# A change to a kernel

A Trainium2 kernel in Tile. Each change is traced through the code before it is run; then its result is given, and at the end why.

## The inputs

From the reference program:

~~~python
D_MODEL = 1024
BATCH = 1
SEQ = 1024
DEPTH = 2
N_META = 16
Q_BLOCK = 128
ROPE_THETA = 10000.0
EPS = 1e-6
MLA_NOPE_DIM = 128
MLA_ROPE_DIM = 64
MLA_V_DIM = 128
MLA_QK_DIM = MLA_NOPE_DIM + MLA_ROPE_DIM
MLA_HEADS = (D_MODEL // 2) // MLA_V_DIM
MLA_Q_RANK = D_MODEL // 4
MLA_KV_RANK = D_MODEL // 8
DIFF_HEAD_DIM = 64
DIFF_V_DIM = 2 * DIFF_HEAD_DIM
DIFF_HEADS = (D_MODEL // 2) // DIFF_V_DIM
MLA_OUT = MLA_HEADS * MLA_V_DIM
DIFF_OUT = DIFF_HEADS * DIFF_V_DIM
MIX_WIDTH = MLA_OUT + DIFF_OUT
IN_SIZES = (MLA_Q_RANK, MLA_KV_RANK, MLA_ROPE_DIM,
            DIFF_HEADS * 2 * DIFF_HEAD_DIM, DIFF_HEADS * 2 * DIFF_HEAD_DIM, DIFF_OUT)
IN_WIDTH = sum(IN_SIZES)
D_FF = -(-8 * D_MODEL // (3 * 256)) * 256
kernel_name = 'hymba_mla_diffattn_swiglu'
_drawn_inputs = setup_inputs
def setup_inputs(seed: int = 0) -> dict:
    key = jax.random.key(seed)
    ks = jax.random.split(key, 24)
    f32 = jnp.float32
    def w(k, shape, fan_in):
        return jax.random.normal(k, shape, f32) * (fan_in ** -0.5)
    def gain(k, shape):
        return 1.0 + 0.02 * jax.random.normal(k, shape, f32)
    return {
        'x': jax.random.normal(ks[0], (BATCH, SEQ, D_MODEL), f32),
        'meta_tokens': jax.random.normal(ks[1], (N_META, D_MODEL), f32),
        'attn_norm': gain(ks[2], (DEPTH, D_MODEL)),
        'w_in': w(ks[3], (DEPTH, D_MODEL, IN_WIDTH), D_MODEL),
        'mla_q_a_norm': gain(ks[4], (DEPTH, MLA_Q_RANK)),
        'w_q_up': w(ks[5], (DEPTH, MLA_Q_RANK, MLA_HEADS * MLA_QK_DIM), MLA_Q_RANK),
        'mla_kv_a_norm': gain(ks[6], (DEPTH, MLA_KV_RANK)),
        'w_kv_up': w(ks[7], (DEPTH, MLA_KV_RANK, MLA_HEADS * (MLA_NOPE_DIM + MLA_V_DIM)), MLA_KV_RANK),
        'mla_q_norm': gain(ks[8], (DEPTH, MLA_QK_DIM)),
        'mla_k_norm': gain(ks[9], (DEPTH, MLA_QK_DIM)),
        'diff_q_norm': gain(ks[10], (DEPTH, DIFF_HEAD_DIM)),
        'diff_k_norm': gain(ks[11], (DEPTH, DIFF_HEAD_DIM)),
        'lambda_q1': 0.1 * jax.random.normal(ks[12], (DEPTH, DIFF_HEAD_DIM), f32),
        'lambda_k1': 0.1 * jax.random.normal(ks[13], (DEPTH, DIFF_HEAD_DIM), f32),
        'lambda_q2': 0.1 * jax.random.normal(ks[14], (DEPTH, DIFF_HEAD_DIM), f32),
        'lambda_k2': 0.1 * jax.random.normal(ks[15], (DEPTH, DIFF_HEAD_DIM), f32),
        'diff_subln': gain(ks[16], (DEPTH, DIFF_V_DIM)),
        'w_o': w(ks[17], (DEPTH, MIX_WIDTH, D_MODEL), MIX_WIDTH),
        'ffn_norm': gain(ks[18], (DEPTH, D_MODEL)),
        'w_gate_up': w(ks[19], (DEPTH, D_MODEL, 2 * D_FF), D_MODEL),
        'w_down': w(ks[20], (DEPTH, D_FF, D_MODEL), D_FF),
    }
def setup_inputs(seed=0):
    import zlib
    import numpy as np
    out = dict(_drawn_inputs(seed))
    spreads = {}
    factors = {'mla_q_a_norm': 8.0,
     'mla_kv_a_norm': 8.0,
     'mla_q_norm': 8.0,
     'mla_k_norm': 8.0,
     'diff_q_norm': 3.907,
     'diff_k_norm': 4.256,
     'diff_subln': 3.709,
     'ffn_norm': 3.155}
    for name, (base, spread) in spreads.items():
        noise = np.random.default_rng([zlib.crc32(name.encode()), seed]).standard_normal(out[name].shape)
        drawn = base * np.exp(spread * noise) if base else spread * noise
        out[name] = __import__('jax').numpy.asarray(drawn.astype(out[name].dtype))
    for name, factor in factors.items():
        out[name] = (out[name] * factor).astype(out[name].dtype)
    return out
~~~

## The kernel

This version passes the check below. Parts that the changes do not touch are left out, as marked.

~~~python
import math
from contextlib import ExitStack
import concourse.bass as bass
import concourse.tile as tile
from concourse import mybir
from concourse._compat import with_exitstack
F32 = mybir.dt.float32
F32R = mybir.dt.float32r
BF16 = mybir.dt.bfloat16
I32 = mybir.dt.int32
AF = mybir.ActivationFunctionType
ALU = mybir.AluOpType
AX = mybir.AxisListType
PSUM = bass.MemoryType.PSUM
P = 128
D = 1024
NC = D // P
DEPTH = 2
SEQ = 1024
NMETA = 16
T = SEQ + NMETA
# ... lines 22 to 24 left out
HD = 64
NOPE = 128
QRANK = 256
KVRANK = 128
# ... lines 29 to 39 left out
WB = 7
CHAIN = -1000
RAWB = 3
# ... lines 43 to 55 left out
DRB = 4
# ... lines 57 to 64 left out
LATE = 3000
# ... lines 66 to 156 left out
class PoolW:
    def __init__(self, rec, cm, name, bufs):
        self.rec, self.cm, self.name, self.bufs = rec, cm, name, bufs
# ... lines 160 to 164 left out
    def tile(self, shape, dtype, tag=None, name=None, bufs=None):
        return self.rec.tile(self.pool, self.name, self.bufs, shape, dtype, tag=tag, name=name, bufs=bufs)
class Recorder:
# ... lines 168 to 173 left out
        self.ops, self.tiles, self.bias = [], {}, 0
# ... lines 175 to 178 left out
    def engine(self, eng):
        rec = self
# ... lines 181 to 184 left out
    def tile(self, pool, pname, pbufs, shape, dtype, tag=None, name=None, bufs=None):
        kw = {"name": name}
        if tag is not None:
            kw["tag"] = tag
        if bufs is not None:
            kw["bufs"] = bufs
        t = pool.tile(shape, dtype, **kw)
        key = (pname, tag or name)
        self.tiles[t.tensor.name] = {"key": key, "bufs": bufs or pbufs, "acc": [], "seq": None, "psum": bass.MemoryType.PSUM in str(t.space).upper()}
        return t
# ... lines 195 to 239 left out
    def cost(eng, name, outs, ins, kw):
# ... lines 241 to 254 left out
        if eng == "scalar":
# ... lines 256 to 258 left out
            c += 93 * sum(1 for k in ("bias", "scale") if hasattr(kw.get(k), "ap"))
# ... lines 260 to 262 left out
        if eng == "vector":
# ... lines 264 to 268 left out
            ptr = sum(1 for a in ins[1:] if name.startswith(("tensor_scalar", "scalar_tensor")) and a.shape[-1] == 1)
            return 62 + (0.52 if fast else 1.04) * n + 68 * min(ptr, 1), 150
        if eng == "gpsimd":
# ... lines 272 to 275 left out
            if name == "tensor_scalar":
                return 150 + 0.84 * n + (93 if ins[1:] and ins[1].shape[-1] == 1 else 0), 150
# ... lines 278 to 280 left out
    def transfer(args, kw):
        o = kw["out"] if "out" in kw else args[0]
        b = 1
        for s in o.shape:
            b *= s
        return b * 4 / (360.0 if o.shape[-1] >= 128 else 180.0 if o.shape[-1] >= 64 else 90.0 if o.shape[-1] >= 32 else 9.0)
    def plan(self, bias):
# ... lines 288 to 290 left out
        for nm, t in self.tiles.items():
            if t.get("all"):
                if t["seq"] is None:
                    by_tag.setdefault(t["key"], []).append(nm)
                else:
                    held[t["key"]] = held.get(t["key"], 0) + 1
        seq = {nm: k for q in by_tag.values() for k, nm in enumerate(q)}
# ... lines 298 to 301 left out
        prio = [o.prio + bias.get(o.cls, 0) for o in ops]
# ... lines 303 to 306 left out
        free, port = dict(self.free), dict(self.port)
        dma_free, load = self.dma_free, self.load
        order, got = [], set()
        def try_alloc(i):
            for nm in ops[i].allocs:
# ... lines 312 to 319 left out
                ready[i] = max(ready[i], st["free"].pop(0))
# ... lines 321 to 333 left out
        for i, o in enumerate(ops):
# ... lines 335 to 337 left out
        while done < len(ops):
# ... lines 339 to 371 left out
            order.append((t, o, end, lat0))
# ... lines 373 to 381 left out
            for nm, n in o.names:
                u = users.get(nm)
                if u:
                    u[1] = max(u[1], end + lat0)
                    u[0] -= n
                    if u[0] == 0:
                        k = self.tiles[nm]["key"]
                        if k in state:
                            state[k]["free"].append(u[1])
                            kick(k)
        return max(free.values()), order, (free, port, dma_free, load)
    def flush(self):
        for o in self.ops:
            for p in o.preds.values():
                p.succ.append(o)
            two = {"tensor", "scalar"} <= {p.eng for p in o.preds.values()}
            o.pre = {"vector": 100 if two else 25, "scalar": 40, "gpsimd": 15, "tensor": 40 if o.name == "transpose" else 0}.get(o.eng, 0)
# ... lines 399 to 418 left out
def trunk_kernel(ctx: ExitStack, tc: tile.TileContext, x, meta_tokens, attn_norm, w_in, qa_norm, w_q_up,
                 kva_norm, w_kv_up, mq_norm, mk_norm, dq_norm, dk_norm, lq1, lk1, lq2, lk2, subln, w_o,
                 ffn_norm, w_gu, w_down, rope, out):
    nc = tc.nc
    rec = Recorder(nc, lambda a: isinstance(a, bass.AP))
    A, V, G, PE = rec.engine("scalar"), rec.engine("vector"), rec.engine("gpsimd"), rec.engine("tensor")
    dma = rec.engine("sync").dma_start
    def pool(name, bufs=1, space=None, side=None):
# ... lines 427 to 431 left out
        return PoolW(rec, tc.tile_pool(name=name, bufs=bufs, **kw), name, bufs)
# ... lines 433 to 436 left out
    G.affine_select(out=maskf, in_=maskf, pattern=[[-1, P]], compare_op=ALU.not_equal, fill=1.0,
                    base=0, channel_multiplier=1)
    identr = const.tile([P, P], F32R, name="ident")
    G.tensor_copy(identr, maskf)
    ident = r32(identr)
# ... lines 442 to 444 left out
    G.affine_select(out=maskf, in_=maskf, pattern=[[-1, P]], compare_op=ALU.is_ge, fill=NEG,
                    base=0, channel_multiplier=1)
    maskb = const.tile([P, P], BF16, name="maskb")
    G.tensor_copy(maskb, maskf)
    ones = const.tile([P, 2], F32, name="ones")
    G.memset(ones, 1.0)
    def col(name, src, n):
        t = const.tile([P, n], F32, name=name)
        dma(out=t, in_=src.rearrange("(c p) -> p c", p=P))
        return t
    def acopy(o, i, scale=None):
        if scale is None:
            A.activation(o, i, AF.Copy)
        else:
            A.activation(o, i, AF.Copy, scale=scale)
    def split(hi, lo, src, scale=None, eng=A):
        if eng is G:
            G.tensor_scalar(hi, src, scale, 1.0, ALU.mult, ALU.mult)
        else:
            acopy(hi, src, scale)
        if scale is None:
            V.tensor_sub(lo, src, r32(hi))
        else:
            V.scalar_tensor_tensor(lo, src, scale, r32(hi), ALU.mult, ALU.subtract)
    def rsqrt(pl, y, m, n, eng=None, tag="rs"):
        eng = eng or V
        t = pl.tile([P, n], F32, tag=tag + "t", name=tag + "t")[:m.shape[0]]
# ... lines 472 to 482 left out
    def rsqrt_exp(pl, y, m, n, eng, tag="rs"):
        t = pl.tile([P, n], F32, tag=tag + "t", name=tag + "t")[:m.shape[0]]
        A.activation(t, m, AF.Ln)
        A.activation(y, t, AF.Exp, scale=-0.5)
# ... lines 487 to 490 left out
    def mm3(*sums):
        n = len(sums[0][1])
        for k in range(n):
            for ps, terms in sums:
                ah, al, bh, bl = terms[k]
                PE.matmul(ps, lhsT=ah, rhs=bh, start=k == 0, stop=False)
                PE.matmul(ps, lhsT=ah, rhs=bl, start=False, stop=False)
                PE.matmul(ps, lhsT=al, rhs=bh, start=False, stop=k == n - 1)
    def mm3_high(ps, terms):
        n = len(terms)
        for k, (ah, al, bh, bl) in enumerate(terms):
            PE.matmul(ps, lhsT=ah, rhs=bh, start=k == 0, stop=False)
            PE.matmul(ps, lhsT=al, rhs=bh, start=False, stop=False)
        for k, (ah, al, bh, bl) in enumerate(terms):
            PE.matmul(ps, lhsT=ah, rhs=bl, start=False, stop=k == n - 1)
    def mm_meta(ps, mt, w, cols):
        wh, wl = w
        for c in range(NC):
            for k in ((0, 1) if c < NC - 1 else (1, 0)):
                if k == 0:
                    PE.matmul(ps[0:48, cols], lhsT=mt[:, c], rhs=wh[c][:, cols], start=c == 0, stop=c == NC - 1)
                else:
                    PE.matmul(ps[0:NMETA, cols], lhsT=mt[:, c, 0:NMETA], rhs=wl[c][:, cols], start=False, stop=False)
    def meta_sum(o, ps, cols):
        if cols.start:
            G.memset(o[:NMETA, 0:cols.start], 0.0)
# ... lines 517 to 549 stand in the diff
        ssc = lp.tile([P, NT, 3], F32, name=f"ssc{l}")
        for t in (rh, rh2, ssh, ssc):
            G.memset(t, 1.0)
# ... lines 553 to 559 stand in the diff
            V.tensor_scalar_add(nlam_all[:, l:l + 1], nlam_all[:, l:l + 1], -(0.8 - 0.6 * math.exp(-0.3 * l)))
    spill = ctx.enter_context(pool("spill", space=bass.MemoryType.DRAM))
    hsctx = ctx.enter_context(ExitStack())
    hsp = hsctx.enter_context(pool("hs0", side="left"))
    xh = hsp.tile([P, NC, T], F32R, name="hh")
    xl = hsp.tile([P, NC, T], F32R, name="hl")
    hh, hT = [xh[:, c] for c in range(NC)], [xl[:, c] for c in range(NC)]
    def first_weights(l, hd, c):
        return w_in[l, c * P:(c + 1) * P, QRANK + KVRANK + HD:QRANK + KVRANK + HD + 1536].rearrange(
            "p (i n) -> p i n", i=3)[:, :, hd * P:(hd + 1) * P]
    odp = ctx.enter_context(pool("od", bufs=4, side="right"))
    w_next, norm_next = {}, []
    def input_norm(pl, pc, tl, acc, nx):
        for t in tl:
            t0, m = tok(t)
            PE.matmul(pc[:m, t:t + 1], lhsT=acc[:, t0:t0 + m], rhs=ones[:, 0:1], start=True, stop=True)
        a_, b_ = tl[0], tl[-1] + 1
        ss, r_ = nx["ssh"], nx["rh"][:, a_:b_]
        if a_ == 0:
            V.tensor_scalar(ss[:NMETA, 0:1], pc[:NMETA, 0:1], 1.0 / D, EPS, ALU.mult, ALU.add)
        f_ = max(a_, 1)
        V.tensor_scalar(ss[:, f_:b_], pc[:, f_:b_], 1.0 / D, EPS, ALU.mult, ALU.add)
        rsqrt(pl, r_, ss[:, a_:b_], b_ - a_, tag="rn")
        V.tensor_mul(nx["rh2"][:, a_:b_], r_, r_)
    for l in range(DEPTH):
        last = l == DEPTH - 1
        g_attn, g_ffn, g_qa, g_kva, g_qk, g_sub, nlam, rh, rh2, ssh, ssc = (lps[l][k] for k in (
            "g_attn", "g_ffn", "g_qa", "g_kva", "g_qk", "g_sub", "nlam", "rh", "rh2", "ssh", "ssc"))
# ... lines 588 to 591 left out
        def rope_tables(pl, srcs, load=dma, gbias=0):
            cg = pl.tile([P, NT, 2, HD], F32, name="cg")
            sg = pl.tile([P, NT, 2, HD], F32, name="sg")
# ... lines 595 to 597 left out
            for i, src in enumerate(srcs):
                gb = pl.tile([P, 1, HD], F32, name=f"gb{i}")
                rec.bias += gbias
                dma(out=gb[:, 0, :], in_=src.partition_broadcast(P))
                rec.bias -= gbias
                V.tensor_mul(cg[:, :, i, :], cg[:, :, 1, :], gb[:, 0:1, :].to_broadcast([P, NT, HD]))
                V.tensor_mul(sg[:, :, i, :], sg[:, :, 1, :], gb[:, 0:1, :].to_broadcast([P, NT, HD]))
            return cg, sg
        def psum(cx, nm, s, x_, t, v, k_=0):
            return [cx.enter_context(pool(f"{nm}{k}{l}", bufs=n, space=PSUM)) for k, n in
                    (("psS", s), ("psX", x_), ("psT", t), ("psV", v)) + ((("psK", k_),) if k_ else ())]
        wk = {}
# ... lines 610 to 617 left out
        def scores(pi, nm, score_mms, sc, nmaps):
            c0, cn, tiles = PAIRS[pi]
            pp = wk["p"]
            probs = []
            rzs = wk["small"].tile([P, 3, 2], F32, tag="rz", name="rz", bufs=4)
            if nmaps == 2 and tiles[0] == 0:
                G.memset(rzs[:, 0], 1.0)
            for t in tiles:
                if t == 0 and last:
                    continue
                t0, rows = tok(t)
                nk = t0 + rows
# ... lines 630 to 638 left out
                zz = wk["small"].tile([P, 2, 3], F32, tag="zz", name="zz", bufs=4)
                for m in range(nmaps):
                    pm = pp.tile([P, T], F32, tag="pm", name=f"pm{nm}")
                    nb = wk["small"].tile([P, 4], F32, tag="nb", name="nb", bufs=4)
                    ex = []
                    for ti, (k0, n) in enumerate(cuts):
                        s = psS.tile([P, 512], F32, tag="s", name=f"s{nm}")
                        nn = 192 if 16 < n < 192 else n
                        mms = score_mms(m, qo, rows, k0, nn)
                        diag = k0 + n == nk
                        for i, (a_, b_) in enumerate(mms):
                            if nn == 16:
                                a_, b_ = r32(a_), r32(b_)
                            PE.matmul(s[:rows, 0:nn], lhsT=a_, rhs=b_, start=i == 0, stop=(not diag) and i == len(mms) - 1)
                        if diag:
                            PE.matmul(s[:rows, n - rows:n], lhsT=identb[:rows, :rows], rhs=maskb[:rows, :rows],
                                      start=False, stop=True)
                        V.tensor_reduce(nb[:rows, ti:ti + 1], s[:rows, 0:n], AX.X, ALU.max, negate=True)
                        ex.append((ti, k0, n, s))
                    nc_ = len(cuts)
                    if nc_ > 2:
                        V.tensor_reduce(nb[:rows, 0:1], nb[:rows, 0:nc_ - 1], AX.X, ALU.min)
                    if nc_ > 1:
                        V.scalar_tensor_tensor(nb[:rows, 3:4], nb[:rows, 0:1], nb[:rows, nc_ - 1:nc_], sc(m, t)[:rows], ALU.min, ALU.mult)
                    else:
                        V.tensor_mul(nb[:rows, 3:4], nb[:rows, 0:1], sc(m, t)[:rows])
                    for (ti, k0, n, s) in ex:
                        A.activation(pm[:rows, k0:k0 + n], s[:rows, 0:n], AF.Exp, bias=nb[:rows, 3:4],
                                     scale=sc(m, t)[:rows], accum_out=zz[:rows, m, ti:ti + 1])
                    probs.append((t, rows, qo, nk, m, pm))
                if len(cuts) > 1:
                    zs = wk["small"].tile([P, 2], F32, tag="zs", name="zs", bufs=4)
                    V.tensor_reduce(zs[:rows, 0:nmaps], zz[:rows, 0:nmaps, 0:len(cuts)], AX.X, ALU.add)
                    zs = zs[:rows, 0:nmaps]
                else:
                    zs = zz[:rows, 0:nmaps, 0]
                rz = rzs[:rows, t - tiles[0], 0:nmaps]
                V.reciprocal(rz, zs)
                if nmaps == 1:
                    pm = probs[-1][5]
                    G.tensor_scalar(pm[:rows, 0:nk], pm[:rows, 0:nk], rz, 1.0, ALU.mult, ALU.mult)
                else:
                    p0, p1 = probs[-2][5], probs[-1][5]
                    cf = wk["small"].tile([P, 1], F32, tag="cf", name="cf", bufs=2)
                    V.scalar_tensor_tensor(cf[:rows], zs[:, 0:1], nlam[:rows], rz[:, 1:2], ALU.mult, ALU.mult)
                    V.scalar_tensor_tensor(p0[:rows, 0:nk], p1[:rows, 0:nk], cf[:rows, 0:1], p0[:rows, 0:nk], ALU.mult, ALU.add)
                    probs.pop()
            return (probs, rzs) if nmaps == 2 else probs
        def values(pi, nm, probs, vt, token_major):
            c0 = PAIRS[pi][0]
            po = psV.tile([P, 512], F32, tag="v", name=f"po{nm}")
            for i, (t, rows, qo, nk, m, pm) in enumerate(probs):
                blocks = [(0, NMETA, 0)] + [(NMETA + P * b, P, b + 1) for b in range(t)]
                for g in range(0, t + 1, 4):
                    grp = blocks[g:g + 4]
                    pst = psT.tile([P, 512], F32, tag="t", name=f"pt{nm}")
                    ph = wk["pt"].tile([P, 512], F32, tag="ph", name=f"ph{nm}")
                    w = min(nk, P)
                    for gi, (k0, kn, vi) in enumerate(grp):
                        PE.transpose(pst[:w, gi * rows:gi * rows + rows], pm[:rows, k0:k0 + w], ident[:rows, :rows])
                    acopy(ph[:w, 0:len(grp) * rows], pst[:w, 0:len(grp) * rows])
                    for gi, (k0, kn, vi) in enumerate(grp):
                        p_ = ph[:w, gi * rows:gi * rows + rows]
                        if token_major:
                            PE.matmul(po[:rows, i * P:i * P + P], lhsT=p_, rhs=vt[:w, vi, :], start=vi == 0, stop=vi == t)
                        else:
                            PE.matmul(po[:, qo:qo + rows], lhsT=vt[:w, vi, :], rhs=p_, start=vi == 0, stop=vi == t)
            return po
        def compressed_norms(pl, pi, eng):
# ... lines 708 to 710 left out
            V.tensor_mul(sp, sp, rh2[:, ts_, None].to_broadcast([P, nt, 3]))
            m3 = pl.tile([P, 3, 3], F32, tag="m3", name="m3")[:, 0:nt]
            V.tensor_scalar(m3[:, :, 0:1], sp[:, :, 0:1], 1.0 / QRANK, EPS, ALU.mult, ALU.add)
            V.tensor_scalar(m3[:, :, 1:3], sp[:, :, 1:3], 1.0 / KVRANK, EPS, ALU.mult, ALU.add)
            rsqrt(pl, fp.rearrange("p a b -> p (a b)"), m3.rearrange("p a b -> p (a b)"), nt * 3, eng, tag="rc")
            eng.tensor_mul(fp, fp, rh[:, ts_, None].to_broadcast([P, nt, 3]))
            eng.tensor_mul(fc2[:, ts_], fp, fp)
        def early(k, wt, xt, raw_tile):
            for cs in (slice(0, 512), slice(512, D)):
                raw = raw_tile()
                dma(out=raw, in_=w_o[l, (HEADS + k) * P:(HEADS + k + 1) * P, cs])
                split(wt[0][:, cs], wt[1][:, cs], raw)
            split(xt[0][:, base:], xt[1][:, base:], oTd[k][:, base:])
        def early_out(wt, xt, pp, tag, cols, add):
            for c in cols:
                cs = slice(c * P, (c + 1) * P)
                for s0, n in DCH:
                    ps = pp.tile([P, 512], F32, tag=tag, name="pe")[:, 0:n]
                    mm3((ps, [(wt[0][:, cs], wt[1][:, cs], xt[0][:, s0:s0 + n], xt[1][:, s0:s0 + n])]))
                    add(c, h[:, c, s0:s0 + n], ps)
        rec.nc.scalar.preload_act_table_set("natural_log_exp_and_others")
        with ExitStack() as dctx:
            psS, psX, psT, psV, *psK = psum(dctx, "d", *DPS)
            wk["p"] = dctx.enter_context(pool(f"dp{l}", bufs=6, side="right"))
            wk["pt"] = dctx.enter_context(pool(f"dpt{l}", bufs=2, side="right"))
            wk["small"] = dctx.enter_context(pool(f"dsm{l}", bufs=3, side="right"))
# ... lines 737 to 739 left out
            xp = dctx.enter_context(pool(f"dx{l}", bufs=2, side="right"))
            wp = dctx.enter_context(pool(f"dw{l}", side="right"))
            sm = wk["small"]
            scr = hpool.tile([P, NC * T], F32R, tag="h", name="scr")
# ... lines 744 to 750 left out
            AW = QRANK + KVRANK + HD
            mt = tp.tile([P, NC, 48], F32R, name="mt")
            def meta_parts():
                for c in range(NC):
                    A.activation(mt[:, c, 0:NMETA], r32(hh[c])[:, 0:NMETA], AF.Copy)
                    V.tensor_copy(mt[:, c, NMETA:].rearrange("p (k n) -> p k n", k=2),
                                  r32(hT[c])[:, None, 0:NMETA].to_broadcast([P, 2, NMETA]))
            cdr = spill.tile([P, 2, 3, T], F32, name=f"c{l}")
            hds = spill.tile([P, NC, T], F32, name=f"hs{l}")
            def residual(c):
                for a_, b_ in ((0, 400), (400, 784), (784, T)):
                    a_ = max(a_, base)
                    hs = wp.tile([P, AW], F32, tag="raw", name="hsum", bufs=DRB)[:, 0:b_ - a_]
                    G.tensor_add(hs, r32(hh[c])[:, a_:b_], r32(hT[c])[:, a_:b_])
                    dma(out=hds[:, c, a_:b_], in_=hs)
            def x_load(t):
                t0, n = tok(t)
                sx = sm.tile([P, 3], F32, tag="sx", name="sx")
                xt = wk["p"].tile([P, T], F32, tag="pm", name="xt")
                dma(out=xt[:n, 0:D], in_=meta_tokens if t == 0 else x[0, t0 - NMETA:t0 - NMETA + n, :])
                if t in SQP:
                    q0, q1 = [wk["pt"].tile([P, 512], F32, tag="ph", name="sqx") for _ in range(2)]
# ... lines 773 to 777 left out
                for i, (a_, b_) in enumerate(() if t in SQP else ((0, 3), (3, 6), (6, 8))):
                    w = (b_ - a_) * P
                    junk = xp.tile([P, AW], F32, tag="xs", name="junk", bufs=3)
                    A.activation(junk[:n, 0:w], xt[:n, a_ * P:b_ * P], AF.Square, accum_out=sx[:n, i:i + 1])
                for a_, b_ in ((0, 4), (4, 8)):
                    pt = psS.tile([P, 512], F32, tag="s", name="px0").rearrange("p (k n) -> p k n", n=P)
                    for k in range(4):
                        PE.transpose(pt[:, k, :n], xt[:n, (a_ + k) * P:(a_ + k + 1) * P], ident[:n, :n])
# ... lines 786 to 788 left out
            def a_proj(pi):
                if pi == 0:
                    wcur["w"] = wh, wl = [], []
                    rec.bias = WBIAS
                    for c in range(NC):
                        raw = wp.tile([P, AW], F32, tag="raw", name="rawa", bufs=DRB)
                        dma(out=raw, in_=w_in[l, c * P:(c + 1) * P, 0:AW])
                        a_ = scr[:, c * AW:(c + 1) * AW]
                        b_ = scr[:, (8 + c) * AW:(9 + c) * AW]
                        split(a_, b_, raw, g_attn[:, c:c + 1])
                        wh.append(a_)
                        wl.append(b_)
                    rec.bias = 0
# ... lines 802 to 805 left out
                for t in tiles:
                    t0, n = tok(t)
                    px = psX.tile([P, 512], F32, tag="x", name="pa")
                    cx = xp.tile([P, AW], F32, tag="xs", name="cx", bufs=3)
                    if t == 0:
                        cols = slice(QRANK if last else 0, AW)
                        mm_meta(px, mt, (wh, wl), cols)
                        meta_sum(cx, px, cols)
                    else:
                        mm3((px[:n, 0:AW], [(hh[c][:, t0:t0 + n], hT[c][:, t0:t0 + n], wh[c], wl[c]) for c in range(NC)]))
                        acopy(cx[:n], px[:n, 0:AW])
                    G.tensor_copy(kr[:n, t, :], cx[:n, QRANK + KVRANK:AW])
                    sq = xp.tile([P, 256], F32, tag="sq", name="sqc")
                    for i, (a_, b_) in enumerate(((0, QRANK), (QRANK, QRANK + KVRANK), (QRANK + KVRANK, AW))):
                        A.activation(sq[:n, 0:b_ - a_], cx[:n, a_:b_], AF.Square, accum_out=ssc[:n, t, i:i + 1])
                    pt = psX.tile([P, 512], F32, tag="x", name="pct")
                    p3 = pt[:, 0:384].rearrange("p (c n) -> p c n", c=3)
                    for c in range(3):
                        PE.transpose(p3[:, c, :n], cx[:n, c * P:(c + 1) * P], ident[:n, :n])
                    cu = xp.tile([P, AW], F32R, tag="xs", name="cu", bufs=3)[:, 0:384].rearrange("p (c n) -> p c n", c=3)
                    split(cu[:, :, :n], cv[:, :, t0 - c0:t0 - c0 + n], p3[:, :, :n])
                    A.dma_start(out=cdr[:, 0, :, t0:t0 + n], in_=r32(cu[:, :, :n]))
                (G.dma_start, dma, A.dma_start)[CVQ[pi]](out=cdr[:, 1, :, c0:c0 + cn], in_=r32(cv[:, :, 0:cn]))
                if pi < FCP:
                    compressed_norms(sm, pi, G)
            def d_weights(hd):
                wcur["w"] = wh, wl = [], []
                rec.bias = WBIAS
                for c in range(NC):
                    if l > 0 and hd == 0 and c in w_next:
# ... lines 836 to 842 stand in the diff
                    a_ = scr[:, c * 384:(c + 1) * 384]
                    b_ = scr[:, (8 + c) * 384:(9 + c) * 384]
                    split(a_, b_, raw, g_attn[:, c:c + 1], G if l == 0 and hd == 0 and c in WPOOL else A)
                    wh.append(a_)
                    wl.append(b_)
                rec.bias = 0
            def d_proj(unit, _):
                hd, pi = unit
                if hd == HEADS:
                    return a_proj(pi)
                if pi == 0:
                    if hd > 0:
                        d_weights(hd)
                    for c in HC[hd]:
                        residual(c)
                    wcur["v"] = kp.tile([P, NT, P], F32, tag="vt", name="vt", bufs=2)
                    G.memset(wcur["v"][:, 0, :], 0.0)
                (wh, wl), vt, kt = wcur["w"], wcur["v"], kts[hd % 2]
                c0, cn, tiles = PAIRS[pi]
                nt = len(tiles)
                ss = sm.tile([P, 3, 4], F32, tag=f"ss{nt}", name="ss")
                rs = sm.tile([P, 3, 4], F32, tag="rs", name="rs")
                ys = []
                if nt == 3:
                    G.memset(ss, 1.0)
                pxs = {}
                for grp in ((tiles,) if pi == 3 else [(t,) for t in (tiles[-2:] + tiles[:-2] if pi == 0 and hd in TORD[l] else tiles)]):
                    sums = []
                    for t in grp:
                        t0, n = tok(t)
                        first = l > 0 and hd == 0 and pi == 1
# ... lines 874 to 877 left out
                        sums.append((pxs[t][:n, 0:384], [(hh[c][:, t0:t0 + n], hT[c][:, t0:t0 + n], wh[c], wl[c])
                                                         for c in range(NC)]))
                    if hd == 0 and pi < 2:
# ... lines 881 to 884 left out
                for ti, t in enumerate(tiles):
                    t0, n = tok(t)
                    px = pxs[t]
                    xs = xp.tile([P, AW], F32, tag="xs", name="xs", bufs=3)
                    if t == 0:
                        meta_sum(xs, px, slice(P if last else 0, 384))
                    else:
                        acopy(xs[:n, 0:256], px[:n, 0:256])
                    acopy(vt[:n, t, :], (xs if t == 0 else px)[:n, 256:384], rh[:n, t:t + 1])
                    sq = xp.tile([P, 256], F32, tag="sq", name="sq")
                    A.activation(sq[:n, 0:256], xs[:n, 0:256], AF.Square)
                    V.tensor_reduce(ss[:n, ti, :], sq[:n, 0:256].rearrange("p (m d) -> p m d", d=HD), AX.X, ALU.add)
                    y = xp.tile([P, 2, 2, HD], F32, tag="y", name="y", bufs=3)
                    w = xp.tile([P, 2, 2, HD], F32, tag="w", name="w")
                    x4 = xs[:n, 0:256].rearrange("p (i m d) -> p i m d", i=2, m=2)
                    V.tensor_mul(y[:n], x4, cg[:n, t, :, None, :].to_broadcast([n, 2, 2, HD]))
                    V.tensor_mul(w[:n], x4, sg[:n, t, :, None, :].to_broadcast([n, 2, 2, HD]))
                    G.tensor_add(y[:n, :, :, 0:32], y[:n, :, :, 0:32], w[:n, :, :, 32:64])
                    G.tensor_add(y[:n, :, :, 32:64], y[:n, :, :, 32:64], w[:n, :, :, 0:32])
                    ys.append(y)
                r2b = rh2[:, tiles[0]:tiles[0] + nt, None].to_broadcast([P, nt, 4])
                r1b = rh[:, tiles[0]:tiles[0] + nt, None].to_broadcast([P, nt, 4])
                V.scalar_tensor_tensor(ss[:, 0:nt], ss[:, 0:nt], 1.0 / HD, r2b, ALU.mult, ALU.mult)
# ... lines 908 to 913 left out
                for ti, t in enumerate(tiles):
                    t0, n = tok(t)
                    PE.transpose(pq[:, t0 - c0:t0 - c0 + n], ys[ti][:n, 0].rearrange("p m d -> p (m d)"), ident[:n, :n])
# ... lines 917 to 927 left out
                for ti, t in enumerate(tiles):
                    t0, n = tok(t)
                    V.tensor_mul(ys[ti][:n, 1], ys[ti][:n, 1], rs[:n, ti, 2:4, None].to_broadcast([n, 2, HD]))
                    PE.transpose(pk[:, t0 - c0:t0 - c0 + n], ys[ti][:n, 1].rearrange("p m d -> p (m d)"), ident[:n, :n])
# ... lines 932 to 936 left out
                def score_mms(m, qo, rows, k0, n, qt=qt, ql=ql, kt=kt):
                    return [(q_[:, m, qo:qo + rows], kt[:, m, k0:k0 + n]) for q_ in (qt, ql)]
# ... lines 939 to 947 left out
            def d_values(unit, st):
                hd, pi = unit
                if hd == HEADS:
                    return
                c0, cn, tiles = PAIRS[pi]
                probs, rz = st[0]
                f0 = probs[0][0] - tiles[0]
                tiles = [p[0] for p in probs]
                nt = len(tiles)
                po = values(pi, "d", probs, st[1], True).rearrange("p (i n) -> p i n", n=P)
                so = sm.tile([P, 3], F32, tag=f"so{nt}", name="so")
                ro = sm.tile([P, 3], F32, tag="ro", name="ro")
                ot = xp.tile([P, 3, P], F32, tag="ot", name="ot", bufs=1)
                if nt == 3:
                    G.memset(so, 1.0)
                for i, t in enumerate(tiles):
                    n = tok(t)[1]
                    sqo = xp.tile([P, P], F32, tag="sqo", name="sqo", bufs=2)
                    A.activation(sqo[:n], po[:n, i], AF.Square, scale=rz[:n, f0 + i, 0:1], accum_out=so[:n, i:i + 1])
                V.tensor_scalar(so[:, 0:nt], so[:, 0:nt], 1.0 / P, EPS, ALU.mult, ALU.add)
                rsqrt_exp(sm, ro[:, 0:nt], so[:, 0:nt], nt, G, tag="ro")
                G.tensor_mul(ro[:, 0:nt], ro[:, 0:nt], rz[:, f0:f0 + nt, 0])
                if nt == 3:
                    V.tensor_scalar_mul(ot[:NMETA, 0], po[:NMETA, 0], ro[:NMETA, 0:1])
                f_ = nt - 2
                V.tensor_mul(ot[:, f_:nt], po[:, f_:nt], ro[:, f_:nt, None].to_broadcast([P, 2, P]))
                pt = psV.tile([P, 512], F32, tag="v", name="pot")
                q0 = tok(tiles[0])[0]
                for i, t in enumerate(tiles):
                    t0, n = tok(t)
# ... lines 978 to 983 stand in the diff
                        x_load(t)
                    s_ = slice(tl[0], tl[-1] + 1)
                    V.tensor_scalar(ssh[:, s_], ssh[:, s_], 1.0 / D, EPS, ALU.mult, ALU.add)
                    rsqrt(sm, rh[:, s_], ssh[:, s_], len(tl))
                    V.tensor_mul(rh2[:, s_], rh[:, s_], rh[:, s_])
# ... lines 989 to 994 stand in the diff
                d_weights(0)
                norm_next.pop()(sm, psV.tile([P, 512], F32, tag="v", name="pc"))
            rec.bias = TLB if l == 0 else 0
            cg, sg = rope_tables(tp, (dq_norm[l], dk_norm[l]))
            rec.bias = 0
            pipeline([(hd, pi) for hd in range(HEADS + 1) for pi in range(4)], (d_proj, d_scores, d_values), DAH, DOR)
            rec.bias = EBIAS[0]
            h = hpool.tile([P, NC, T], F32, tag="h", name="h")
            eraw = wk["p"].tile([P, T], F32, tag="pm", name="eraw")
            raws = [eraw[:, 0:512], eraw[:, 512:D]]
            ewt, ext = [[wk["p"].tile([P, T], F32R, tag="pm", name=nm) for _ in range(2)] for nm in ("ewt", "ext")]
            early(0, ewt, ext, lambda: raws.pop(0))
            def add(c, o, ps):
                if c in E0V:
                    V.tensor_copy(o, ps)
                else:
                    acopy(o, ps)
            early_out(ewt, ext, psS, "s", range(NC - 1, -1, -1), add)
            rec.bias = 0
            rec.flush()
        hsctx.close()
        with ExitStack() as mctx:
            psS, psX, psT, psV, *psK = psum(mctx, "m", *MPS)
            omp = octx.enter_context(pool(f"om{l}", bufs=4, side="right"))
            oTm = [omp.tile([P, T], F32, tag="o", name=f"oTm{k}") for k in range(HEADS)]
            oT = oTm + oTd
            xp = mctx.enter_context(pool(f"mx{l}", bufs=2, side="right"))
            wp = mctx.enter_context(pool(f"mw{l}", bufs=2, side="right"))
            tp = mctx.enter_context(pool(f"mtab{l}", side="right"))
            wk["small"] = mctx.enter_context(pool(f"msm{l}", bufs=3, side="right"))
            wk["p"] = mctx.enter_context(pool(f"mp{l}", bufs=4, side="right"))
            qp = mctx.enter_context(pool(f"mq{l}", bufs=2, side="right"))
            wk["pt"] = mctx.enter_context(pool(f"mpt{l}", bufs=2, side="right"))
# ... lines 1028 to 1031 left out
            for c0, c1 in ((0, 272), (272, 528), (528, T)):
                dma(out=r32(chl)[:, :, :, c0:c1], in_=cdr[:, :, :, c0:c1])
                if c0 == 0:
                    cg, sg = rope_tables(tp, (mq_norm[l, NOPE:NOPE + HD], mk_norm[l, NOPE:NOPE + HD]), dma, GBB)
            for pi in range(FCP, 4):
                rec.bias = FCB
                compressed_norms(wk["small"], pi, V)
                rec.bias = 0
            sm = wk["small"]
            QW = NOPE + HD
            def m_weights(hd):
                rq = wp.tile([P, 2, QW], F32, tag="rq", name="rq", bufs=1)
                dma(out=rq, in_=w_q_up[l, :, hd * QW:(hd + 1) * QW].rearrange("(c p) n -> p c n", p=P))
                rkv = wp.tile([P, 2 * P], F32, tag="rkv", name="rkv", bufs=1)
                dma(out=rkv, in_=w_kv_up[l, :, hd * 256:(hd + 1) * 256])
                qh = wp.tile([P, 2, QW], F32R, tag="qh", name="qh")
                ql = wp.tile([P, 2, QW], F32R, tag="ql", name="ql")
                for c in range(2):
                    split(qh[:, c], ql[:, c], rq[:, c], g_qa[:, c:c + 1])
                kvh = wp.tile([P, 256], F32R, tag="kvh", name="kvh")
                kvl = wp.tile([P, 256], F32R, tag="kvl", name="kvl")
                split(kvh, kvl, rkv, g_kva[:, 0:1])
                wcur["w"] = qh, ql, kvh, kvl
            def m_proj(unit, _):
                hd, pi = unit
                if hd in RH:
                    k = 4 * RH.index(hd) + pi
                    for c in range(k * NC // (4 * len(RH)), (k + 1) * NC // (4 * len(RH))):
                        residual_add(c)
                if pi == 0:
                    if hd > 0:
                        m_weights(hd)
# ... lines 1064 to 1075 left out
                for ti, t in enumerate(tiles):
# ... lines 1077 to 1082 left out
                    xs = xp.tile([P, 512], F32, tag="xs", name="mxs", bufs=6)
                    if t == 0 and last:
                        G.memset(xs[:n, 0:QW], 0.0)
                    else:
                        acopy(xs[:n, 0:QW], px[:n, 0:QW])
                    acopy(xs[:n, 256:512], px[:n, 256:512])
                    V.tensor_scalar_mul(vt[:n, t, :], xs[:n, 384:512], fkv)
                    sq = xp.tile([P, QW], F32, tag="sq", name="msq")
                    A.activation(sq[:n], xs[:n, 0:QW], AF.Square, accum_out=ss[:n, ti, 0:1])
                    A.activation(sq[:n, 0:NOPE], xs[:n, 256:384], AF.Square, accum_out=ss[:n, ti, 1:2])
                    y = xp.tile([P, 256], F32, tag="y", name="my", bufs=4)
                    w = xp.tile([P, HD], F32, tag="w", name="mw")
                    xr = xs[:n, NOPE:QW]
# ... lines 1096 to 1099 left out
                    ys.append((y, xs))
                if hd == 0:
                    rec.bias = KRB
                    k_rope(pi)
                    rec.bias = 0
# ... lines 1105 to 1117 left out
                for ti, t in enumerate(tiles):
                    t0, n = tok(t)
                    PE.transpose(pq[:, t0 - c0:t0 - c0 + n], ys[ti][1][:n, 0:128], ident[:n, :n])
                split(qt[:, 0, 0:cn], qt[:, 1, 0:cn], pq[:, 0:cn], g_qk[:, 0:1])
                pk = (psK[0] if psK else psT).tile([P, 512], F32, tag="k" if psK else "t", name="mpk")
                for ti, t in enumerate(tiles):
# ... lines 1124 to 1126 left out
                    PE.transpose(pk[:, t0 - c0:t0 - c0 + n], ys[ti][0][:n, 128:256], ident[:n, :n])
                split(kt[:, 0, c0:c0 + cn], kt[:, 1, c0:c0 + cn], pk[:, 0:cn])
                pr_ = (psK[0] if psK else psT).tile([P, 512], F32, tag="k" if psK else "t", name="mpr")
                for ti, t in enumerate(tiles):
                    t0, n = tok(t)
                    PE.transpose(pr_[:, t0 - c0:t0 - c0 + n], ys[ti][0][:n, 0:128], ident[:n, :n])
# ... lines 1133 to 1139 left out
                def score_mms(m, qo, rows, k0, n, qt=qt, kt=kt):
                    q_ = [qt[:, i, qo:qo + rows] for i in range(4)]
# ... lines 1142 to 1147 left out
            def early_add(m):
                def add(c, o, ps):
                    if c % 4 < m:
                        et = cp_.tile([P, 512], F32, tag="et", name="et", bufs=ETB)[:, 0:ps.shape[-1]]
# ... lines 1152 to 1158 left out
            early(1, *e1, lambda: cp_.tile([P, 512], F32, tag="et", name="raw", bufs=ETB))
            def residual_add(c):
                for s0, n in DCH:
                    et = cp_.tile([P, 512], F32, tag="et", name="hr", bufs=ETB)[:, 0:n]
                    dma(out=et, in_=hds[:, c, s0:s0 + n])
                    G.tensor_add(h[:, c, s0:s0 + n], h[:, c, s0:s0 + n], et)
            def k_rope(pi):
                tl = PAIRS[pi][2]
                ts_, nt = slice(tl[0], tl[-1] + 1), len(tl)
                w = xp.tile([P, 2, 3, HD], F32, tag="wr", name="wr", bufs=1)[:, :, 0:nt]
# ... lines 1169 to 1173 left out
            def m_scores(unit, st):
                if unit == (0, 0):
                    rec.bias = EBIAS[1]
                    early_out(*e1, psS, "s", range(NC), early_add(2))
                    rec.bias = 0
# ... lines 1179 to 1184 left out
            pipeline([(hd, pi) for hd in range(HEADS) for pi in range(4)], (m_proj, m_scores, m_values), MAH, MOR)
            ews = cp_.tile([P, 6, T], F32R, tag="ch", name="ews")
            ewt, ext = [ews[:, 0], ews[:, 1]], [ews[:, 2], ews[:, 3]]
            rec.bias = EBIAS[2]
            early(2, ewt, ext, lambda: cp_.tile([P, 512], F32, tag="et", name="raw", bufs=ETB))
            rec.bias = EBIAS[3]
            early_out(ewt, ext, psX, "x", range(NC), early_add(1))
            rec.bias = 0
            rec.flush()
# ... lines 1194 to 1201 left out
        hsp = hsctx.enter_context(pool(f"hs{l + 1}", bufs=NC, side="left"))
        adr = spill.tile([P, NJ // 2 - 2, 7, HN], F32, name=f"a{l}")
        adp = spill.tile([P, 4, T], F32, name=f"ap{l}")
        hdr = spill.tile([P, NC, T], F32, name=f"h{l}")
        with ExitStack() as fctx:
            wp = fctx.enter_context(pool(f"fw{l}", bufs=WB, side="right"))
# ... lines 1208 to 1215 left out
            def halves(nm):
                t = {k: hsp.tile([P, T], F32R, tag=nm, name=f"{nm}{k}") for k in sorted(range(NC), key=lambda k: k - 4 in EARLY)}
                return [t[k] for k in range(NC)]
            def raw_tile(src, nm, nb=4):
                raw = wp.tile([P, T], F32, tag="raw", name=nm, bufs=RAWB)[:, 0:256 * nb].rearrange("p (c n) -> p c n", c=nb)
                dma(out=raw, in_=src.rearrange("(c p) n -> p c n", p=P))
                return raw
            def operand(src):
                nb = src.shape[1]
                hi = wp.tile([P, 4, P], F32R, tag="wh", name="wh")[:, 0:nb]
                lo = wp.tile([P, 4, P], F32R, tag="wl", name="wl")[:, 0:nb]
                split(hi, lo, src)
                return hi, lo
            def product(ps, n, w, b, s0, first, stop=True, more=False):
                kw = dict(skip_group_check=True) if more else {}
                wh, wl = w
                for c in range(len(b)):
                    bh, bl = (x[:, s0:s0 + n] for x in b[c])
                    PE.matmul(ps, lhsT=wh[:, c], rhs=bh, start=first and c == 0, stop=False, **kw)
                    PE.matmul(ps, lhsT=wh[:, c], rhs=bl, start=False, stop=False, **kw)
                    PE.matmul(ps, lhsT=wl[:, c], rhs=bh, start=False, stop=stop and c == len(b) - 1, **kw)
# ... lines 1237 to 1240 left out
            def squares(acc, src, n, first):
                if first:
                    A.activation(acc, src, AF.Square)
                else:
                    sq = tp.tile([P, UW], F32, tag="s1", name="sqf")
                    A.activation(sq[:, 0:n], src, AF.Square)
# ... lines 1247 to 1249 left out
            hn = [None] * NC
# ... lines 1251 to 1281 left out
            def combos(ck):
# ... lines 1283 to 1290 left out
                xs = [(r32(hn[c]), r32(hn[c + 4])) for c in range(4)]
# ... lines 1292 to 1465 left out
            places = [(omp, "o")] * 2 + [(hsp, "nh"), (hsp, "nl")] * NC + [(odp, "o")] * 4 + [(omp, "o")] * 2
            count = [0]
            def place(nm):
                pl, tag = places[count[0] % len(places)]
                count[0] += 1
                return pl.tile([P, T], F32R, tag=tag, name=nm)
# ... lines 1472 to 1487 left out
                        rb = wp.tile([P, T], F32, tag="raw", name="rb", bufs=RAWB)[:, 0:1024].rearrange("p (j n) -> p j n", j=2)
                        dma(out=rb, in_=w_down[l, r0 + 4 * P:r0 + 6 * P, 256 * p:256 * p + 512].rearrange("(j p) n -> p j n", p=P))
                    rd = wp.tile([P, T], F32, tag="raw", name="rd2", bufs=RAWB)[:, 0:1024].rearrange("p (q j n) -> p q j n", q=2, j=2)
# ... lines 1491 to 1569 left out
            for j0 in (0, NJ - 2):
# ... lines 1571 to 1577 left out
                    ra = wp.tile([P, T], F32, tag="raw", name="ra", bufs=RAWB)
# ... lines 1579 to 1585 left out
                        rd = wp.tile([P, T], F32, tag="raw", name="rd", bufs=RAWB)[:, 0:D].rearrange("p (j n) -> p j n", j=2)
# ... lines 1587 to 1595 left out
                if final and not last:
                    for c in range(WN):
                        w2 = odp.tile([P, T], F32R, tag="o", name="wnext")
                        raw = wp.tile([P, T], F32, tag="raw", name="rawn", bufs=RAWB)[:, 0:384]
# ... lines 1600 to 1655 left out
def kernel(**inputs):
# ... lines 1657 to 1664 left out
    for name, arr in feeds:
        a = _np.ascontiguousarray(arr)
        arrays[f"in_{name}_dram"] = a
        args.append(nc.dram_tensor(f"in_{name}_dram", a.shape, _mybir.dt.from_np(a.dtype), kind="ExternalInput").ap())
    for i, (shape, dtype) in enumerate(_OUTS):
        dt = _mybir.dt.from_np(_np.dtype(dtype))
        args.append(nc.dram_tensor(f"out_{i}_dram", shape, dt, kind="ExternalOutput").ap())
# ... lines 1672 to 1677 left out
~~~

## The check

Each version is built for the chip and then run in the instruction-level simulator with its race detector on. The run must end, and the outputs must be finite and agree with the reference within bounds. A version can fail by a data race, a semaphore race, a deadlock, NaN or inf, wrong values, a read of memory that it has not written, or a refusal by the build. The simulator fills memory that was never written with NaN and refuses most reads of bytes that still belong to an earlier tile. Tile gives a tile its slot at its first write; tiles of one tag take their slots in the order in which the code first writes them, while other ready work may be reordered; a deadlock over slots is found when the kernel is built. The race detector takes semaphore waits and drains, with what follows from them, as order. Queue order serves between TensorE's matmuls and transposes, except in the row-tile case below; on another engine it does not order a compute instruction's write after an earlier compute instruction's read, whatever the distance. It also counts as data races, when nothing orders them, two engines on one PSUM bank and 32-partition quadrant, reads included; two matmuls from different row tiles of one tiling mode into one bank and quadrant; and two Pool instructions in which different Q7 cores both read or both write the same 16 partitions, the cores being counted from each operand's start partition. A wait on an engine's compute instruction covers its earlier compute instructions. Most reads of SBUF or PSUM bytes last written under another tensor's name are refused, padding included.

## Change 1, to the kernel above

~~~diff
--- before.py
+++ after.py
@@ -517,33 +517,49 @@
         acopy(o[:NMETA, cols], ps[0:NMETA, cols])
         V.tensor_add(o[:NMETA, cols], o[:NMETA, cols], ps[32:32 + NMETA, cols])
     lp = ctx.enter_context(pool("layers", side="left"))
-    def gain(name, src, n, late=True):
-        t = lp.tile([P, DEPTH, n], F32, name=name)
-        rec.bias = LATE if late else 0
-        dma(out=t, in_=src.rearrange("l (c p) -> p l c", p=P))
+    GAINS = (("g_ffn", ffn_norm), ("g_qa", qa_norm), ("g_kva", kva_norm), ("g_sub", subln), ("g_k", mk_norm[:, 0:NOPE]),
+             ("g_qk", mq_norm[:, 0:NOPE]))
+    gs, places, row = {"g_attn": lp.tile([P, DEPTH, NC], F32, name="g_attn")}, [], 0
+    gall = lp.tile([P, DEPTH * (NC + 6) + 4 * DEPTH], F32, name="gains")
+    for name, src in GAINS:
+        n = DEPTH * src.shape[1] // P
+        gs[name] = gall[:, row:row + n].rearrange("p (l n) -> p l n", l=DEPTH)
+        places.append((row, n, src.rearrange("l (c p) -> (l c) p", p=P)))
+        row += n
+    lamv = gall[:HD, row:row + 4 * DEPTH].rearrange("p (k l) -> p l k", k=4)
+    g_k = gs.pop("g_k")
+    lams = lp.tile([P, DEPTH, 2], F32, name="lams")
+    lam4 = lp.tile([HD, DEPTH, 2], F32, name="lam4")
+    nlam_all = lp.tile([P, DEPTH], F32, name="nlam")
+    def first_gains(pl, pp):
+        rows = pl.tile([P, 448], F32, tag="xs", name="grow", bufs=3)[:DEPTH * NC, 0:P]
+        dma(out=rows, in_=attn_norm.rearrange("l (c p) -> (l c) p", p=P))
+        pg = pp.tile([P, 512], F32, tag="v", name="pga")[:, 0:DEPTH * NC]
+        PE.transpose(pg, rows, ident[:DEPTH * NC, :DEPTH * NC])
+        V.tensor_copy(gs["g_attn"].rearrange("p l c -> p (l c)"), pg)
+    def other_gains(pl, pp):
+        rec.bias = LATE
+        n_ = row + 4 * DEPTH
+        rows = pl.tile([P, 448], F32, tag="xs", name="grow2", bufs=3)[:n_, 0:P]
+        G.memset(rows, 0.0)
+        for r, n, src in places:
+            A.dma_start(out=rows[r:r + n], in_=src)
+        for k, src in enumerate((lq1, lk1, lq2, lk2)):
+            A.dma_start(out=rows[row + k * DEPTH:row + (k + 1) * DEPTH, 0:HD], in_=src)
+        pg = pp.tile([P, 512], F32, tag="v", name="pgo")[:, 0:n_]
+        PE.transpose(pg, rows, ident[:n_, :n_])
+        V.tensor_copy(gall, pg)
+        V.tensor_mul(gs["g_qk"], gs["g_qk"], g_k)
+        for l in range(DEPTH):
+            V.tensor_scalar_mul(gs["g_sub"][:, l], gs["g_sub"][:, l], 0.2 + 0.6 * math.exp(-0.3 * l))
+        V.tensor_mul(lam4, lamv[:, :, 0::2], lamv[:, :, 1::2])
         rec.bias = 0
-        return t
-    gs = dict(g_attn=gain("g_attn", attn_norm, NC, False), g_ffn=gain("g_ffn", ffn_norm, NC), g_qa=gain("g_qa", qa_norm, 2),
-              g_kva=gain("g_kva", kva_norm, 1), g_sub=gain("g_sub", subln, 1))
-    g_k = gain("g_k", mk_norm[:, 0:NOPE], 1)
-    gs["g_qk"] = gain("g_qk", mq_norm[:, 0:NOPE], 1)
-    V.tensor_mul(gs["g_qk"], gs["g_qk"], g_k)
-    lams = lp.tile([P, DEPTH, 2], F32, name="lams")
-    lam4 = lp.tile([HD, DEPTH, 4], F32, name="lam4")
-    nlam_all = lp.tile([P, DEPTH], F32, name="nlam")
-    rec.bias = LATE
-    for k, src in enumerate((lq1, lk1, lq2, lk2)):
-        dma(out=lam4[:, :, k], in_=src.rearrange("l d -> d l"))
-    rec.bias = 0
-    V.tensor_mul(lam4[:, :, 0:2], lam4[:, :, 0::2], lam4[:, :, 1::2])
     kr = lp.tile([P, NT, HD], F32, name="kr")
     G.memset(kr, 0.0)
     fc = lp.tile([P, NT, 3], F32, name="fc")
     fc2 = lp.tile([P, NT, 3], F32, name="fc2")
     lps = []
     for l in range(DEPTH):
-        lam_init = 0.8 - 0.6 * math.exp(-0.3 * l)
-        V.tensor_scalar_mul(gs["g_sub"][:, l], gs["g_sub"][:, l], 1.0 - lam_init)
         rh = lp.tile([P, NT], F32, name=f"rh{l}")
         rh2 = lp.tile([P, NT], F32, name=f"rh2{l}")
         ssh = lp.tile([P, NT], F32, name=f"ssh{l}")
@@ -553,7 +569,7 @@
         lps.append(dict({k: v[:, l] for k, v in gs.items()}, nlam=nlam_all[:, l:l + 1], rh=rh, rh2=rh2, ssh=ssh, ssc=ssc))
     def lambdas(pp):
         pl = pp.tile([P, 512], F32, tag="v", name="pl")
-        PE.matmul(pl[:, 0:2 * DEPTH], lhsT=ones[:HD, 0:1].to_broadcast([HD, P]), rhs=lam4[:, :, 0:2], start=True, stop=True)
+        PE.matmul(pl[:, 0:2 * DEPTH], lhsT=ones[:HD, 0:1].to_broadcast([HD, P]), rhs=lam4, start=True, stop=True)
         A.activation(lams.rearrange("p a b -> p (a b)"), pl[:, 0:2 * DEPTH], AF.Exp)
         V.tensor_sub(nlam_all, lams[:, :, 1], lams[:, :, 0])
         for l in range(DEPTH):
@@ -836,7 +852,12 @@
                         wh.append(w_next[c][0])
                         wl.append(w_next[c][1])
                         continue
-                    raw = wp.tile([P, AW], F32, tag="raw", name="raw", bufs=DRB)[:, 0:384]
+                    if l == 0 and hd == 0 and c >= DRB:
+                        if c % 2 == 0:
+                            two = wk["p"].tile([P, T], F32, tag="pm", name="raw2")
+                        raw = two[:, 384 * (c % 2):384 * (c % 2) + 384]
+                    else:
+                        raw = wp.tile([P, AW], F32, tag="raw", name="raw", bufs=DRB)[:, 0:384]
                     rec.bias = RLB[c] if l == 0 and hd == 0 else WBIAS
                     dma(out=raw.rearrange("p (i n) -> p i n", i=3), in_=first_weights(l, hd, c))
                     rec.bias = WBIAS
@@ -978,6 +999,7 @@
                     PE.transpose(pt[:, t0 - q0:t0 - q0 + n], ot[:n, i], ident[:n, :n])
                 acopy(oTd[hd][:, q0:c0 + cn], pt[:, 0:c0 + cn - q0], g_sub)
             if l == 0:
+                first_gains(xp, psV)
                 for pi in range(4):
                     tl = PAIRS[pi][2]
                     for t in tl:
@@ -989,6 +1011,7 @@
                     if pi == 0:
                         meta_parts()
                         d_weights(0)
+                other_gains(xp, psV)
                 lambdas(psV)
             else:
                 meta_parts()
~~~

### Trace

1. Hunks in diff order.
 - Hunk 1: the per-gain tiles and strided loads go. In come one tile `gall`, the views `gs[...]` and `lamv`, a smaller `lam4`, and the closures `first_gains` and `other_gains`. These take one `xs` slot (SBUF) and one `v` slot (PSUM) each.
 - Hunk 1 also moves the `g_sub` scaling from the depth loop into `other_gains`.
 - Hunk 2: `lambdas` uses `rhs=lam4` in place of `lam4[:, :, 0:2]`.
 - Hunk 3: in `d_weights(0)` of layer 0, chunks 4 to 7 land in two `pm` tiles instead of `raw` tiles.
 - Hunks 4 and 5: `first_gains(xp, psV)` is called before the x loop, and `other_gains(xp, psV)` before `lambdas(psV)`.

2. Column count of `gall`. The width is `DEPTH * (NC + 6) + 4 * DEPTH` = 2·14 + 8 = 36. With `n = DEPTH * src.shape[1] // P`: g_ffn 2·1024/128 = 16, g_qa 4, g_kva 2, g_sub 2, g_k 2, g_qk 2. The offsets are 0, 16, 20, 22, 24, 26, and `row` ends at 28. `lamv` takes columns 28 to 35. The total is 36, equal to `n_`, so `V.tensor_copy(gall, pg)` is [128, 36] to [128, 36].

3. Row order of the gains. Is (l c) in the DRAM view the same as the (l n) of the SBUF view? Row r + l·(n/2) + c holds `src[l, c*128 : c*128+128]`. After the transpose, column r + l·(n/2) + c holds that vector along partitions. The view `"p (l n) -> p l n", l=DEPTH` reads index [p, l, c] from exactly that column. The old load put `src[l, c*P + p]` at [p, l, c], so the values agree. For `attn_norm`, 16 rows map to `"p l c -> p (l c)"`, the same order.

4. Can (l c) be grouped on each source? For `attn_norm` and `ffn_norm` the l stride is 1024 = 8·128. For `qa_norm` it is 256 = 2·128. `kva_norm` and `subln` have c = 1 and stride 128. For `mk_norm[:, 0:NOPE]` and `mq_norm[:, 0:NOPE]` the l stride is 192, not 128, but c has size 1. The grouped dimension is therefore one step of 192 with count 2, which an access pattern can express. The builder's handling of the size-one member is not printed. A refusal is conceivable, but nothing printed shows one.

5. Lambda order. The rows are `row + k * DEPTH + l` = 28 + 2k + l, with 64 elements each. `lamv` is `"p (k l) -> p l k"`, k = 4, so [p, l, k] is column 28 + 2k + l. `lamv[:, :, 0::2]` gives k = 0, 2 (lq1, lq2) and `1::2` gives k = 1, 3 (lk1, lk2). Then lam4[:, l, 0] = q1·k1 and lam4[:, l, 1] = q2·k2. The old product was the same, and `lams[:, :, 1]` minus `lams[:, :, 0]` keeps its meaning. `rhs=lam4` is [64, 2, 2], four columns into `pl[:, 0:4]`, with K = 64 on both operands.

6. Unwritten bytes. The lambda rows fill only columns 0 to 63 of 128. Does the transpose read NaN in 64 to 127? `G.memset(rows, 0.0)` covers [36, 128] before the DMAs, so those bytes are zero. In `first_gains` the DMA writes `rows[:16, 0:128]` completely, and the transpose reads only that. The rest of each `xs` slot is not read under these names.

7. Order inside `other_gains`. The Pool memset is followed by ten `A.dma_start` calls into rows 0–15, 16–19, 20–21, 22–23, 24–25, 26–27, 28–29, 30–31, 32–33 and 34–35. These are disjoint from each other but overlap the memset. The Trainium skill's DMA page says transfers on one queue do not complete in order and that the completion semaphore is what orders them. Tile makes the waits from overlapping accesses, both for memset to DMA and for all ten DMAs to the transpose. `rows` is an ordinary pool tile, and every access goes through the recorder. No hand-made semaphore is involved, so no race is found.

8. Operand legality. The transpose has input [36, 128], identity `ident[:36, :36]` and output [128, 36] in one PSUM bank, fp32 throughout. All start at partition 0. VectorE reads PSUM and writes SBUF fp32 with one PSUM input. The memset is Pool on SBUF, and its start partition is 0. DMA destinations at partitions such as 22 or 34 are DMA writes, not engine operands. `V.tensor_mul(lam4, ...)` runs on 64 partitions, with all operands from partition 0.

9. Readers before writers? `g_attn` is now written in `first_gains`. Its first printed reader is `d_weights(0)`, called after the x tiles of pi 0 and hence recorded later. `g_sub` is read in `d_values` through the view `v[:, l]`. `g_qa`, `g_kva` and `g_qk` are read in the mctx phase. `nlam` is read in `scores`. All of those come after `other_gains` and `lambdas` in the record. Both layers' columns are produced in the layer-0 calls, so layer 1 needs no new write. `lps` holds views made earlier, and views do not read.

10. Scaling. The old factor was 1 − (0.8 − 0.6·exp(−0.3l)) = 0.2 + 0.6·exp(−0.3l). The new factor is the same and is applied once per l. `V.tensor_mul(gs["g_qk"], gs["g_qk"], g_k)` also occurs once, and `gs.pop("g_k")` keeps g_k out of `lps`.

11. Closure names. `places` is bound again in the FFN part: `places = [(omp, "o")] * 2 + ...`. Does `other_gains` see the wrong list? The call sits under `if l == 0:` in the dctx phase, before the FFN of layer 0 runs, and it is not called for l = 1. It unpacks triples from the first list. No printed line rebinds `row`; the loops in `scores` bind `rows` locally.

12. Slots under the late bias. `grow2` is an `xs` tile with `rec.bias = LATE`, and later `xs` tiles are first written behind it. Can this cycle? `grow2` needs one of three `xs` slots. Earlier holders are `grow` and the `junk` tiles, freed by the `g_attn` transpose and the squares, none of which needs `grow2`. Its DMAs read only DRAM. `pgo` needs a `v` slot whose earlier holders (`pga`, and any in omitted lines) finish by a VectorE copy. `pl` comes behind `pgo` and needs `lam4`, which needs `pgo`: the same direction. The bias delays work but adds no edge.

13. Chunks 4 to 7. With DRB = 4: c = 4 allocates `two` and raw = columns 0:384; c = 5 uses 384:768 of it; c = 6 allocates again; c = 7 uses 384:768. T = 1040, so 768 fits. `two` is bound at c = 4 before c = 5 needs it, as `w_next` is not used at l = 0. The split reads exactly what each DMA wrote. The `pm` tag has 6 slots. Earlier `xt` tiles are freed by their transposes and squares, and each `raw2` is freed after two splits that need only `g_attn` and `scr`. No wait leads back. `RLB[c]` is in omitted lines; it only shifts priority. Chunks 0 to 3 use the four `raw` slots with no reuse.

14. Space. `gall` is 144 bytes per partition and replaces several small tiles; `lam4` halves. No pool gains slots, since `xs`, `v` and `pm` keep their counts, and [P, 448] equals the AW size. No growth threatens the limit.

15. Weighing. The riskiest new access is the transpose of `rows`, whose columns 64 to 127 are not loaded in the lambda rows. It is closed by `G.memset(rows, 0.0)`. What remains is how the builder groups the stride-192 sources and how it emits a transpose behind ten DMAs. Neither is shown to fail. The forecast is a pass.

Verdict before the run: it passes the check (chance of passing: 84 in 100).

### Result

The version passed the check.

## Why change 1 passed

A near version read memory that it had not written, or went out of bounds:

~~~text
RuntimeError: Attempt to read data for sbuf tensor gains_72 (id: 12) accessed memory that's uninitialized
~~~

From that version to this one:

~~~diff
--- before.py
+++ after.py
@@ -551,4 +551,6 @@
         V.tensor_copy(gall, pg)
         V.tensor_mul(gs["g_qk"], gs["g_qk"], g_k)
+        for l in range(DEPTH):
+            V.tensor_scalar_mul(gs["g_sub"][:, l], gs["g_sub"][:, l], 0.2 + 0.6 * math.exp(-0.3 * l))
         V.tensor_mul(lam4, lamv[:, :, 0::2], lamv[:, :, 1::2])
         rec.bias = 0
@@ -559,6 +561,4 @@
     lps = []
     for l in range(DEPTH):
-        lam_init = 0.8 - 0.6 * math.exp(-0.3 * l)
-        V.tensor_scalar_mul(gs["g_sub"][:, l], gs["g_sub"][:, l], 1.0 - lam_init)
         rh = lp.tile([P, NT], F32, name=f"rh{l}")
         rh2 = lp.tile([P, NT], F32, name=f"rh2{l}")
~~~

The most fragile point is the scaling of `g_sub`, which reads and writes `gs["g_sub"]` in place. After this change that name is a view of `gall`, and `gall` has one writer of all its columns, `V.tensor_copy(gall, pg)` in `other_gains`. That closure is only called under `if l == 0:`, long after the depth loop that builds `lps`.

The near version still scaled in that depth loop with `V.tensor_scalar_mul(gs["g_sub"][:, l], gs["g_sub"][:, l], 1.0 - lam_init)`. Those calls are recorded before the copy, so they read columns nobody has written. The message names tensor `gains_72`, and `gall` is created with `name="gains"`. The first such read in the code is therefore the scaling. The message does not print the instruction, but the two versions differ only in where that scaling stands, and moving it behind the copy removed the error.

In the passing version the loop stands after the copy, so recorded order gives write, then scale, then the reads in `d_values`. The kernel before the change was safe with the early loop because each `gain` call recorded its DMA at once, ahead of the scaling; the late bias changed only its priority.

The deciding rule, that unwritten memory is refused, is the check's and shows in the message. That a dependency follows the recorded order of accesses comes from how the kernel's recorder, and then Tile, tracks them.

On a chip. No chip run of this version is shown, and a pass in the simulator leaves that open.

The trace in hindsight. The forecast was right. Steps 2, 3 and 5 recount correctly: offsets 0, 16, 20, 22, 24, 26, then 28 to 35, 36 columns in all, with ten DMAs in step 7.

Step 9 came nearest to the deciding point but listed only `g_sub` reads in `d_values`. The in-place scaling is itself a reader of `gall`, and step 10 tested its factor and its count, not its place after `V.tensor_copy(gall, pg)`. So the one risk the near version exposes was noted in step 1 as a move and never tested.

Step 4 left open the grouping of the stride-192 sources, and step 15 repeated it; the pass settles that the build accepts it. Step 12 leaned partly on omitted lines for earlier holders of `v`.

To carry over. When separately loaded tiles become views of one tile filled later by a closure, list every use of the old names, in-place updates included, and check that each is recorded after the call that fills the tile.
